# A change to a kernel

A Trainium2 kernel in Tile for eight cores. Each change is traced through the code before it is run; then its result is given, and at the end why.

## The inputs

From the reference program:

~~~python
D_MODEL = 2048
BATCH = 1
SEQ = 256
DEPTH = 1
A_HEADS = 8
A_HEAD_DIM = 128
A_WIDTH = A_HEADS * A_HEAD_DIM
MOBA_BLOCK = 256
MOBA_TOPK = 3
MOBA_QBLOCK = 64
R_HEADS = 4
R_QK_DIM = 256
R_V_DIM = 512
R_QK_WIDTH = R_HEADS * R_QK_DIM
R_V_WIDTH = R_HEADS * R_V_DIM
R_CHUNK = 256
_FF_RAW = -(-8 * D_MODEL // 3)
D_FF = -(-_FF_RAW // 256) * 256
EPS = 1e-6
SEQ_ALIGN = 256
kernel_name = "moba_retention_gated_hybrid"
_drawn_inputs = setup_float32
def setup_float32(seed: int = 0) -> dict:
    key = jax.random.key(0)
    ks = jax.random.split(key, 12)
    _, in_cols = _split_points()
    f32 = jnp.float32
    def w(k, shape, fan_in):
        return jax.random.normal(k, shape, f32) * (fan_in ** -0.5)
    def gain(k, shape):
        return 1.0 + 0.02 * jax.random.normal(k, shape, f32)
    return {
        "x": jax.random.normal(ks[0], (BATCH, SEQ, D_MODEL), f32),
        "w_in": w(ks[1], (DEPTH, D_MODEL, in_cols), D_MODEL),
        "w_o_attn": w(ks[2], (DEPTH, A_WIDTH, D_MODEL), A_WIDTH),
        "w_o_ret": w(ks[3], (DEPTH, R_V_WIDTH, D_MODEL), R_V_WIDTH),
        "w_out": w(ks[4], (DEPTH, D_MODEL, D_MODEL), D_MODEL),
        "q_norm": gain(ks[5], (DEPTH, A_HEAD_DIM)),
        "k_norm": gain(ks[6], (DEPTH, A_HEAD_DIM)),
        "norm_mix": gain(ks[7], (DEPTH, D_MODEL)),
        "norm_ffn": gain(ks[8], (DEPTH, D_MODEL)),
        "w_ffn_in": w(ks[9], (DEPTH, D_MODEL, 2 * D_FF), D_MODEL),
        "w_ffn_out": w(ks[10], (DEPTH, D_FF, D_MODEL), D_FF),
    }
def setup_float32(seed=0):
    import zlib
    import numpy as np
    out = dict(_drawn_inputs(seed))
    spreads = {}
    factors = {'q_norm': 8.0, 'k_norm': 8.0, 'norm_mix': 3.675, 'norm_ffn': 4.09}
    for name, (base, spread) in spreads.items():
        noise = np.random.default_rng([zlib.crc32(name.encode()), seed]).standard_normal(out[name].shape)
        drawn = base * np.exp(spread * noise) if base else spread * noise
        out[name] = __import__('jax').numpy.asarray(drawn.astype(out[name].dtype))
    for name, factor in factors.items():
        out[name] = (out[name] * factor).astype(out[name].dtype)
    return out
def setup_inputs():
    return {k: jnp.asarray(v).astype(jnp.bfloat16) for k, v in setup_float32(0).items()}
~~~

## The kernel

This version passes the check below.

~~~python
import numpy as np
from concourse import mybir
import concourse.bass as bass
from concourse.libnrt import PhysicalAddress, get_dma_mask_from_physical, logical_to_physical_core_id
BF = mybir.dt.bfloat16
F32 = mybir.dt.float32
F16 = mybir.dt.float16
ACT = mybir.ActivationFunctionType
ALU = mybir.AluOpType
AX = mybir.AxisListType
EPS = 1e-6
G8 = [list(range(8))]
def input_shard_spec():
    ax = ("core_a", "core_b", "hbm")
    return {
        "w_o_attn": (None, None, ax),
        "w_o_ret": (None, None, ax),
        "w_out": (None, None, ax),
        "w_ffn_out": (None, None, ax),
        "norm_ffn": (None, ax),
    }
HS = 1.0 / 64
def _tables():
    c = np.arange(8)
    lg = np.log(1.0 - 2.0 ** (-5.0 - (c // 2)))
    row = np.stack([-(2.0 ** -(c + 1.0)), -lg, 128.0 * lg - np.log(16.0)], axis=1)
    return np.ascontiguousarray(np.broadcast_to(row[:, None, :], (8, 128, 3)).astype(np.float32))
def _phys(arm, rank):
    base = arm.logical - arm.logical % 8
    return PhysicalAddress.from_phys(logical_to_physical_core_id(base + rank, arm.node_id_4, trn_type="TRN2"))
def kernel(tc, ins, outs):
    nc = tc.nc
    out = outs[0][0]
    x = ins["x"][0]
    w_in = ins["w_in"][0].rearrange("(k p) n -> p k n", p=128)
    w_fi2 = ins["w_ffn_in"][0].rearrange("(k p) (s n) -> p k s n", p=128, s=2)
    w_oa = ins["w_o_attn"][0].rearrange("(k p) n -> p k n", p=128)
    w_or = ins["w_o_ret"][0].rearrange("(k p) n -> p k n", p=128)
    w_ot = ins["w_out"][0].rearrange("(k p) n -> p k n", p=128)
    w_fo = ins["w_ffn_out"][0]
    V, S, T, P = nc.vector, nc.scalar, nc.tensor, nc.gpsimd
    tab_d = nc.inline_tensor(_tables(), name="tab")
    pid = nc.sync.partition_id()
    with tc.sbuf_pool(name="sb", bufs=1) as sb, tc.psum_pool(name="ps", bufs=8) as pp, tc.manual_schedule():
        def st(shape, dt, name, tag=None):
            return sb.tile(shape, dt, name=name, tag=tag or name)
        cnt = [0]
        def bank(dt=F32):
            cnt[0] += 1
            return pp.tile([128, 512 if dt == F32 else 1024], dt, name=f"bk{cnt[0]}", tag="bk")
        QKp = st([128, 2, 512], BF, "qk_pair")
        SRb = st([128, 4], F32, "stat_pair")
        PRb = [st([128, 2, 384], F16, f"qkv_pair{t}") for t in range(2)]
        ORa = st([128, 8, 512], BF, "or_all")
        OAa = st([128, 8, 256], BF, "oa_all")
        MGa = [st([128, 8, 256], BF, f"mg_all{h}") for h in range(2)]
        X1a = st([128, 2, 8, 256], BF, "x1_all")
        SQa = st([128, 2, 8], F32, "sq_all")
        ACa = [st([128, 8, 256], BF, f"ac_all{t}") for t in range(6)]
        OUa = MGa
        allb = [QKp, SRb, *PRb, ORa, OAa, *MGa, X1a, SQa, *ACa]
        hist = []
        def after(d, i, why):
            tc.add_manual_dep(d.ins, i.ins.name,
                              mybir.DependencyInfo(mybir.DependencyClass.Sync, mybir.DependencyReason.DATA),
                              reason=why)
        def load(dst, src, gate=True, behind=None, depth=4):
            d = nc.sync.dma_start(out=dst, in_=src)
            if gate and len(hist) >= depth:
                after(d, hist[-depth], "keep the weight queue short")
            if behind is not None:
                after(d, behind, "leave the queue to the exchange")
            hist.append(d)
            return d
        vecs = st([16, 128], BF, "vecs")
        vec2 = st([4, 128], BF, "vec2")
        idf = st([128, 128], F32, "idf")
        S.dma_start(out=vecs[:], in_=ins["norm_mix"][0].rearrange("(a b) -> a b", b=128))
        P.memset(idf[:], 0.0)
        P.affine_select(out=idf[:], in_=idf[:], compare_op=ALU.not_equal, fill=1.0, base=0, pattern=[[-1, 128]],
                        channel_multiplier=1)
        oneb = st([128, 128], BF, "oneb")
        P.memset(oneb[:], 1.0)
        mh = st([128, 8], F32, "mh")
        P.memset(mh[:], -0.5)
        rel = st([128, 256], F32, "rel")
        P.iota(rel[:], pattern=[[-1, 256]], base=128, channel_multiplier=1, allow_small_or_imprecise_dtypes=True)
        P.dma_start(out=vec2[0:2, :], in_=ins["norm_ffn"][0].rearrange("(a b) -> a b", b=128))
        P.dma_start(out=vec2[2:3, :], in_=ins["q_norm"][:, :])
        P.dma_start(out=vec2[3:4, :], in_=ins["k_norm"][:, :])
        xv = x.rearrange("(t p) c -> p t c", p=128)
        wqk, wvr = [], []
        xs = st([128, 2, 2048], BF, "xs")
        def load_x(q):
            c = slice(q * 512, (q + 1) * 512)
            if q == 1:
                S.dma_start(out=xs[:, :, c], in_=xv[:, :, c])
            else:
                load(xs[:, :, c], xv[:, :, c], gate=False)
        cst = st([128, 3], F32, "cst")
        load_x(0)
        load_x(1)
        for q in range(4):
            w = st([128, 2, 4, 256], BF, f"wqk{q}")
            load(w[:, 0], w_in[:, 4 * q:4 * q + 4, bass.ds((pid % 2) * 1024 + (pid // 2) * 256 + 3072, 256)], gate=q > 1)
            if 0 < q < 3:
                load_x(q + 1)
            load(w[:, 1], w_in[:, 4 * q:4 * q + 4, bass.ds(pid * 256 + 5120, 256)], gate=q > 1)
            if q == 1:
                nc.sync.dma_start(out=cst[:], in_=tab_d[bass.ds(pid, 1), :, :].rearrange("o p f -> p (o f)"))
            wqk.append(w[:, 0])
            wvr.append(w[:, 1])
        def load_half(src_fn, name, n, k0=0, ks=8, tag=None):
            w = st([128, ks, n], BF, name, tag)
            for j in range(0, ks, 4):
                load(w[:, j:j + 4, :], src_fn(k0 + j, 4))
            return w
        def win(base, n):
            return lambda k0, ks: w_in[:, k0:k0 + ks, bass.ds(pid * n + base, n)]
        w8 = []
        for i in range(3):
            w = st([128, 8, 256], BF, f"w8{i}")
            w8.append(w)
        for j in range(0, 8, 4):
            for i in range(3):
                load(w8[i][:, j:j + 4, :], w_in[:, bass.ds((pid % 2) * 8 + j, 4), bass.ds((pid // 2) * 256 + 1024 * i, 256)])
        wgr = [load_half(win(7168, 256), f"wgr{i}", 256, 8 * i) for i in range(2)]
        wga = [load_half(win(9216, 256), f"wga{i}", 256, 8 * i) for i in range(2)]
        wgt = [load_half(win(11264, 256), f"wgt{i}", 256, 8 * i) for i in range(2)]
        wor = [load_half(lambda k0, ks: w_or[:, k0:k0 + ks, :], f"wor{i}", 256, 8 * i) for i in range(2)]
        woa = load_half(lambda k0, ks: w_oa[:, k0:k0 + ks, :], "woa", 256, 0, 8)
        xown = st([128, 2, 256], BF, "xown")
        wot = [st([128, 8, 256], BF, f"wot{i}", f"wgr{i}") for i in range(2)]
        def load_ot(j, behind=None):
            load(wot[j // 2][:, j % 2 * 4:j % 2 * 4 + 4, :], w_ot[:, 4 * j:4 * j + 4, :], behind=behind)
        for j in range(3):
            load_ot(j)
        wfi = []
        nfi = [0]
        def load_fi(n, behind=None):
            while n > 0:
                q, k, u = nfi[0] // 4, nfi[0] // 2 % 2, nfi[0] % 2
                if k == 0 and u == 0:
                    wfi.append(st([128, 2, 1408], BF, f"wfi{q}",
                                  ("wqk0", "wqk1", "wqk2", "wqk3", "wga0", "wga1", "wgt0", "wgt1")[q]))
                m = 2 if u == 0 and n > 1 else 1
                load(wfi[q][:, k, u * 704:(u + m) * 704].rearrange("p (s n) -> p s n", s=m),
                     w_fi2[:, 2 * q + k, u:u + m, bass.ds(pid * 704, 704)], behind=behind, depth=3)
                nfi[0] += m
                n -= m
        wz = st([128, 512], BF, "wz", "sqjunk")
        V.memset(wz[:], 0.0)
        wb = bank()
        for i in range(5):
            T.matmul(wb[:], wz[:, 0:128], wz[:], start=True, stop=True)
        actw = st([128, 1], F32, "actw")
        S.activation(actw[:], wz[:, 0:1], ACT.Tanh)
        idb = st([128, 128], BF, "idb")
        V.tensor_copy(idb[:], idf[:])
        gv = st([128, 16], F32, "gv")
        pidv = nc.vector.partition_id()
        par8 = (pidv % 2) * 8
        with tc.collective(replica_groups=G8, shared_outs=[b[:] for b in allb], sems=21) as cc:
            semi = iter(cc.sems)
            def gather(dst, src):
                sem = next(semi)
                inc = cc.remote_dma_broadcast_einops(dst, src, remote_sem=sem, repeat="R p f -> S p R f")
                cc.wait_inc(sem, inc, acquire=[dst])
            def to_pair(buf, dst_of, src, both):
                sem = next(semi)
                for arm in tc.SwitchCoreId([mybir.EngineType.Pool], n=512):
                    rk = arm.logical % 8
                    to = [_phys(arm, rk ^ 1)] + ([_phys(arm, rk)] if both else [])
                    d = dst_of(rk)
                    dsts = [bass.Dst(d, rid=p.rid, pnc=p.pnc, write_sem=sem.sem) for p in to]
                    kw = dict(dsts=dsts) if both else dict(dst=dsts[0])
                    cc.remote_dma_fused([bass.RemoteDMATransfer(dma_engine_mask=0xffff, src=src, **kw)])
                cc.wait_inc(sem, 32 if both else 16, acquire=[buf])
            sq = st([128, 512], BF, "sqjunk")
            ssx = st([128, 2, 4], F32, "ssx")
            hT = st([128, 16, 256], F16, "hT")
            acc = [bank() for _ in range(4)]
            def x_in(q):
                bv = [bank(BF)[:, 0:512].rearrange("p (k t) -> p k t", k=2) for _ in range(2)]
                for kk in range(4):
                    if q == 0 and kk == 2:
                        pv = bank(BF)
                        T.transpose(pv[:, 0:16], vecs[:, :], idb[0:16, 0:16])
                        V.tensor_scalar(gv[:], pv[:, 0:16], HS, None, ALU.mult)
                    for t in range(2):
                        T.transpose(bv[kk // 2][:, kk % 2, t * 128:(t + 1) * 128],
                                    xs[:, t, (4 * q + kk) * 128:(4 * q + kk + 1) * 128], idb[:])
                V.tensor_tensor(hT[:, 4 * q:4 * q + 2, :], bv[0],
                                gv[:, 4 * q:4 * q + 2].unsqueeze(2).to_broadcast([128, 2, 256]), ALU.mult)
                for kk in range(2, 4):
                    S.activation(hT[:, 4 * q + kk, :], bv[1][:, kk - 2, :], ACT.Copy,
                                 scale=gv[:, 4 * q + kk:4 * q + kk + 1])
            def x_mm(q):
                for e in range(4):
                    for kk in range(4):
                        kt = 4 * q + kk
                        f = dict(start=kt == 0, stop=kt == 15)
                        if e < 2:
                            T.matmul(acc[e][:, 0:256], wqk[q][:, kk, e * 128:(e + 1) * 128], hT[:, kt, :], **f)
                        else:
                            T.matmul(acc[e][:, 0:256], hT[:, kt, (e - 2) * 128:(e - 1) * 128], wvr[q][:, kk, :], **f)
            def x_sq(q):
                for t in range(2):
                    S.activation(sq[:], xs[:, t, q * 512:(q + 1) * 512], ACT.Square, accum_out=ssx[:, t, q:q + 1])
            x_in(0)
            for q in range(4):
                if q < 3:
                    x_in(q + 1)
                x_mm(q)
                x_sq(q)
            hO = st([128, 8, 256], F16, "hO")
            for i in range(2):
                V.tensor_copy(hO[:, 4 * i:4 * i + 4, :], hT[:, bass.ds(par8 + 4 * i, 4), :])
            V.tensor_copy(xown[:], xs[:, :, bass.ds(pidv * 256, 256)])
            r = st([128, 2], F32, "r")
            r0 = st([128, 2], F32, "r0")
            rr2 = st([128, 2], F32, "rr2")
            rh = st([128, 2], F32, "rh")
            dg = st([128, 2, 2, 128], BF, "dg")
            V.tensor_reduce(r0[:], ssx[:], AX.X, ALU.add)
            V.tensor_scalar(r0[:], r0[:], 1.0 / 2048, EPS, ALU.mult, ALU.add)
            P.tensor_tensor(r[:], r0[:], mh[:, 0:2], ALU.pow)
            qko = st([128, 512], BF, "qko")
            V.tensor_copy(qko[:, 0:256], acc[0][:, 0:256])
            S.activation(qko[:, 256:512], acc[1][:, 0:256], ACT.Copy)
            to_pair(QKp[:], lambda rk: QKp[:, rk % 2, :], qko[:], True)
            V.tensor_scalar(r[:], r[:], 1.0 / HS, None, ALU.mult)
            V.tensor_tensor(rr2[:], r[:], r[:], ALU.mult)
            vr = [st([128, 256], BF, f"vr{t}") for t in range(2)]
            for t in range(2):
                S.activation(vr[t][:], acc[2 + t][:, 0:256], ACT.Copy, scale=rr2[:, t:t + 1])
            idh = st([128, 128], F16, "idh")
            V.tensor_copy(idh[:], idf[:])
            id2 = st([128, 128], BF, "id2")
            V.tensor_scalar(id2[:], idf[:], 2.0, None, ALU.mult)
            V.tensor_scalar(rh[:], r[:], 0.5, None, ALU.mult)
            def diag(dst, col, t):
                V.tensor_scalar(dst[:, 0, t, :], idf[:], col, None, ALU.mult)
                V.scalar_tensor_tensor(dst[:, 1, t, :], idf[:], col, dst[:, 0, t, :], ALU.mult, ALU.subtract)
            def spread(b, src):
                for i in range(2):
                    T.matmul(b[:, 0:256], oneb[:], src[:, i].rearrange("p t f -> p (t f)"), start=i == 0, stop=i == 1)
            for t in range(2):
                diag(dg, r[:, t:t + 1], t)
            dmask = st([128, 256], F32, "dmask")
            alb = st([128, 256], F32, "alb")
            S.activation(dmask[:], rel[:], ACT.Exp, bias=cst[:, 2:3], scale=cst[:, 1:2])
            P.affine_select(out=dmask[:], in_=dmask[:], compare_op=ALU.is_ge, fill=0.0, base=0, pattern=[[1, 256]],
                            channel_multiplier=-1)
            P.tensor_scalar(alb[:], rel[:], cst[:, 0:1], None, ALU.mult)
            P.affine_select(out=alb[:], in_=alb[:], compare_op=ALU.is_ge, fill=-1e30, base=128, pattern=[[-1, 256]],
                            channel_multiplier=1)
            def pair_sum(t, src):
                sem = next(semi)
                for arm in tc.SwitchCoreId([mybir.EngineType.Pool], n=512):
                    rk = arm.logical % 8
                    tr_ = []
                    for slot, to, mask in ((1, rk ^ 1, 0x00ff), (0, rk, 0xff00)):
                        p = _phys(arm, to)
                        tr_.append(bass.RemoteDMATransfer(
                            dma_engine_mask=mask, src=src[:, to % 2].rearrange("p a b -> p (a b)"),
                            dst=bass.Dst(PRb[t][:, slot, :], rid=p.rid, pnc=p.pnc, write_sem=sem.sem)))
                    cc.remote_dma_fused(tr_)
                cc.wait_inc(sem, 16, acquire=[PRb[t][:]])
            def qkv(t, mid=None):
                bq, bv_ = bank(), bank()
                for kt in range(8):
                    if kt == 4 and mid is not None:
                        mid()
                    lh = hO[:, kt, t * 128:(t + 1) * 128]
                    for i in range(2):
                        T.matmul(bq[:, i * 256:(i + 1) * 256], lh, w8[i][:, kt, :],
                                 start=kt == 0 and i == 0, stop=kt == 7 and i == 1)
                    T.matmul(bv_[:, 0:256], lh, w8[2][:, kt, :], start=kt == 0, stop=kt == 7)
                part = st([128, 2, 3, 128], F16, f"part{t}")
                V.tensor_scalar(part[:, :, 0:2, :], bq[:].rearrange("p (i a f) -> p a i f", i=2, a=2),
                                r[:, t:t + 1], None, ALU.mult)
                S.activation(part[:, :, 2, :], bv_[:, 0:256].rearrange("p (a f) -> p a f", a=2), ACT.Copy,
                             scale=r[:, t:t + 1])
                pair_sum(t, part)
            inn = []
            def inner():
                for j in range(2):
                    b = bank()
                    n = 256 - 128 * j
                    for e in range(2):
                        T.matmul(b[:, 0:n], QKp[:, 1, e * 256 + j * 128:e * 256 + (j + 1) * 128],
                                 QKp[:, 0, e * 256 + j * 128:e * 256 + 256], start=e == 0, stop=e == 1)
                    s_ = st([128, n], BF, f"inn{j}")
                    V.tensor_tensor(s_[:], b[:, 0:n], dmask[:, 0:n], ALU.mult)
                    inn.append(s_)
            rka = st([128, 2, 2], F32, "rka")
            ssa = st([128, 2, 2], F32, "ssa")
            sqa = st([128, 128], F32, "sqa")
            qf = [st([128, 256], F32, f"qf{t}", f"thg{t}") for t in range(2)]
            qh = [st([128, 256], F16, f"qh{t}") for t in range(2)]
            va = [st([128, 128], BF, f"va{t}") for t in range(2)]
            def an_sum(t):
                V.tensor_tensor(qf[t][:], PRb[t][:, 0, 0:256], PRb[t][:, 1, 0:256], ALU.add)
                for i in range(2):
                    S.activation(sqa[:], qf[t][:, i * 128:(i + 1) * 128], ACT.Square, accum_out=ssa[:, t, i:i + 1])
            def an_pow(t):
                V.tensor_scalar(rka[:, t, :], ssa[:, t, :], 1.0 / 128, EPS, ALU.mult, ALU.add)
                P.tensor_tensor(rka[:, t, :], rka[:, t, :], mh[:, 0:2], ALU.pow)
            def an_scale(t):
                V.tensor_scalar(qh[t][:, 0:128], qf[t][:, 0:128], rka[:, t, 0:1], None, ALU.mult)
                S.activation(qh[t][:, 128:256], qf[t][:, 128:256], ACT.Copy, scale=rka[:, t, 1:2])
            def an_v(t):
                P.tensor_tensor(va[t][:], PRb[t][:, 0, 256:384], PRb[t][:, 1, 256:384], ALU.add)
            sg = [st([128, 256], F32, f"sg{t}") for t in range(2)]
            gb = [None, None]
            def hs(kt, t=None):
                return hT[:, kt, :] if t is None else hT[:, kt, t * 128:(t + 1) * 128]
            def g_r(t, k0=0, k1=16):
                if k0 == 0:
                    gb[t] = bank()
                for kt in range(k0, k1):
                    T.matmul(gb[t][:, 0:256], hs(kt, t), wgr[kt // 8][:, kt % 8, :], start=kt == 0, stop=kt == 15)
            thg = [None, None]
            def g_th(t):
                thg[t] = st([128, 256], F32, f"th{t}", f"gs{t}")
                S.activation(thg[t][:], gb[t][:, 0:256], ACT.Tanh, scale=rh[:, t:t + 1])
            def g_sg(t):
                V.scalar_tensor_tensor(sg[t][:], thg[t][:], 1.0, gb[t][:, 0:256], ALU.add, ALU.mult)
            ta = st([128, 2, 256], F32, "ta")
            tr = st([128, 2, 256], F32, "tr")
            gbank = {}
            def gate_mm(w, ct, k0=0, k1=16):
                key = (id(w), ct)
                if key not in gbank:
                    gbank[key] = bank()
                for kt in range(k0, k1):
                    T.matmul(gbank[key][:, 0:256], w[kt // 8][:, kt % 8, ct * 128:(ct + 1) * 128], hs(kt),
                             start=kt == 0, stop=kt == 15)
            def gate_ev(w, dst, ct):
                t_ = st([128, 256], F32, "gtmp", tag="gtmp")
                V.tensor_tensor(t_[:], gbank[id(w), ct][:, 0:256], rB[:], ALU.mult)
                S.activation(dst[:, ct, :], t_[:], ACT.Tanh, scale=0.5)
            gqk = st([128, 1], F32, "gqk")
            gvh = st([128, 2], F32, "gvh")
            qkT = st([128, 2, 2, 128], F16, "qkT")
            def qk_T():
                ptb = [bank(F16), bank(F16)]
                for i in range(2):
                    for t in range(2):
                        T.transpose(ptb[i][:, t * 128:(t + 1) * 128], qh[t][:, i * 128:(i + 1) * 128], idh[:])
                V.tensor_scalar(qkT[:, 0].rearrange("p t f -> p (t f)"), ptb[0][:, 0:256], gqk[:], None, ALU.mult)
                S.activation(qkT[:, 1].rearrange("p t f -> p (t f)"), ptb[1][:, 0:256], ACT.Copy)
            scb = [None]
            pe = [None, None]
            nmx = st([128, 2], F32, "nmx")
            sme = st([128, 2], F32, "sme")
            def scores(t):
                if t == 0:
                    scb[0] = bank()
                n = 128 + 128 * t
                T.matmul(scb[0][:, 128 * t:128 * t + n], qkT[:, 0, t, :],
                         qkT[:, 1, 0:t + 1, :].rearrange("p a b -> p (a b)"), start=True, stop=True)
            def smax(t):
                n = 128 + 128 * t
                s_ = st([128, n], F32, f"s{t}")
                V.tensor_tensor(s_[:], scb[0][:, 128 * t:128 * t + n], alb[:, 256 - n:256], ALU.add)
                V.tensor_reduce(nmx[:, t:t + 1], s_[:], AX.X, ALU.max)
                V.tensor_scalar(nmx[:, t:t + 1], nmx[:, t:t + 1], -1.0, None, ALU.mult)
                pe[t] = st([128, n], F16, f"p{t}")
                S.activation(pe[t][:], s_[:], ACT.Exp, bias=nmx[:, t:t + 1], accum_out=sme[:, t:t + 1])
            def snorm(t):
                V.reciprocal(sme[:, t:t + 1], sme[:, t:t + 1])
                V.tensor_scalar(pe[t][:], pe[t][:], sme[:, t:t + 1], None, ALU.mult)
            def load_ft():
                wft = st([128, 4, 256], BF, "wft", "xs")
                tail = w_fo.rearrange("(j s q) n -> s q j n", j=4, s=2)
                for s in range(2):
                    load(wft[64 * s:64 * s + 64, :, :], tail[s, 640:704, :, :])
                return wft
            qkv(0)
            inner()
            pv2 = bank(BF)
            T.transpose(pv2[:, 0:4], vec2[:, :], idb[0:4, 0:4])
            rb = bank()
            spread(rb, dg)
            rB = st([128, 256], F32, "rB")
            S.activation(rB[:], rb[:, 0:256], ACT.Copy)
            gv2 = st([128, 4], F32, "gv2")
            V.tensor_copy(gv2[:], pv2[:, 0:4])
            V.tensor_scalar(gqk[:], gv2[:, 2:3], gv2[:, 3:4], 128.0 ** -0.5, ALU.mult, ALU.mult)
            V.tensor_scalar(gvh[:], gv2[:, 0:2], 0.5, None, ALU.mult)
            y = bank()
            bst = st([128, 2, 6], F32, "bst")
            sta = st([128, 2, 2], F32, "sta")
            def ret_y():
                T.matmul(y[:, 0:256], inn[0][:, 0:128], vr[0][:], start=True, stop=True)
                T.matmul(y[:, 256:512], inn[0][:, 128:256], vr[0][:], start=True, stop=False)
                T.matmul(y[:, 256:512], inn[1][:], vr[1][:], start=False, stop=True)
                for t in range(2):
                    V.bn_stats(bst[:, t, :], y[:, t * 256:(t + 1) * 256])
                for t in range(2):
                    V.bn_aggr(sta[:, t, :], bst[:, t, :])
                to_pair(SRb[:], lambda rk: SRb[:], sta[:].rearrange("p a b -> p (a b)"), False)
                an_sum(0)
            qkv(1, ret_y)
            an_pow(0)
            an_v(0)
            an_scale(0)
            g_r(0)
            g_r(1)
            g_th(0)
            var = st([128, 2], F32, "var")
            s2 = st([128, 2], F32, "s2")
            nm = st([128, 2], F32, "nm")
            df = st([128, 4], F32, "df")
            sm = st([128, 2, 2], F32, "sm")
            V.tensor_tensor(df[:], sta[:].rearrange("p a b -> p (a b)"), SRb[:], ALU.subtract)
            V.tensor_tensor(sm[:].rearrange("p a b -> p (a b)"), sta[:].rearrange("p a b -> p (a b)"), SRb[:], ALU.add)
            dm = df[:].rearrange("p (t s) -> p t s", s=2)[:, :, 0]
            V.tensor_tensor(var[:], dm, dm, ALU.mult)
            V.scalar_tensor_tensor(var[:], var[:], 0.5, sm[:, :, 1], ALU.mult, ALU.add)
            V.scalar_tensor_tensor(var[:], var[:], 0.5, rr2[:], ALU.mult, ALU.mult)
            V.tensor_scalar(var[:], var[:], EPS, None, ALU.add)
            P.tensor_tensor(s2[:], var[:], mh[:, 0:2], ALU.pow)
            an_sum(1)
            an_pow(1)
            an_v(1)
            V.scalar_tensor_tensor(s2[:], s2[:], 0.5, rr2[:], ALU.mult, ALU.mult)
            V.scalar_tensor_tensor(nm[:], sm[:, :, 0], -0.5, s2[:], ALU.mult, ALU.mult)
            g_sg(0)
            z = [st([128, 256], F32, f"z{t}", f"zz{t}") for t in range(2)]
            orr = [st([128, 256], BF, f"orr{t}") for t in range(2)]
            def ret_z(t):
                S.activation(z[t][:], y[:, t * 256:(t + 1) * 256], ACT.Identity, bias=nm[:, t:t + 1],
                             scale=s2[:, t:t + 1])
            g_th(1)
            ret_z(0)
            an_scale(1)
            ret_z(1)
            g_sg(1)
            P.tensor_tensor(orr[0][:], z[0][:], sg[0][:], ALU.mult)
            V.tensor_tensor(orr[1][:], z[1][:], sg[1][:], ALU.mult)
            gate_mm(wga, 0, 0, 12)
            qk_T()
            gate_mm(wga, 0, 12, 16)
            po = [bank(BF), bank(BF)]
            gate_mm(wga, 1, 0, 3)
            for t in range(2):
                for e in range(2):
                    T.transpose(po[e][:, t * 128:(t + 1) * 128], orr[t][:, e * 128:(e + 1) * 128], idb[:])
            orb = st([128, 512], BF, "orb")
            V.tensor_copy(orb[:, 0:256], po[0][:, 0:256])
            S.activation(orb[:, 256:512], po[1][:, 0:256], ACT.Copy)
            gather(ORa[:], orb[:])
            scores(0)
            scores(1)
            smax(0)
            smax(1)
            gate_ev(wga, ta, 0)
            snorm(0)
            snorm(1)
            gate_mm(wga, 1, 3, 16)
            gate_mm(wgt, 0, 0, 10)
            ptp = bank(F16)
            T.transpose(ptp[:, 0:128], pe[0][:], idh[:])
            T.transpose(ptp[:, 128:256], pe[1][:, 0:128], idh[:])
            T.transpose(ptp[:, 256:384], pe[1][:, 128:256], idh[:])
            pT = st([128, 384], F16, "pT")
            V.tensor_copy(pT[:], ptp[:, 0:384])
            gate_mm(wgt, 0, 10, 13)
            oT = bank()
            T.matmul(oT[:, 0:256], va[0][:], pT[:, 0:256], start=True, stop=False)
            T.matmul(oT[:, 128:256], va[1][:], pT[:, 256:384], start=False, stop=True)
            oab = st([128, 256], BF, "oab")
            last = V.tensor_copy(oab[:], oT[:, 0:256])
            gather(OAa[:], oab[:])
            load_ot(3, behind=last)
            gate_ev(wga, ta, 1)
            gate_mm(wgt, 0, 13, 16)
            gate_ev(wgt, tr, 0)
            gate_mm(wgt, 1)
            gate_ev(wgt, tr, 1)
            wft = load_ft()
            load_fi(2)
            def oproj(h):
                bA, bR = [bank(), bank()], bank()
                t2 = st([128, 2, 128], F32, f"m2{h}", "s1")
                m = st([128, 2, 128], BF, f"mg{h}")
                hsl = slice(h * 128, (h + 1) * 128)
                for ct in range(2):
                    c = slice(ct * 128, (ct + 1) * 128)
                    for k in range(16):
                        o0 = (k % 2) * 256 + h * 128
                        T.matmul(bR[:, c], wor[k // 8][:, k % 8, c], ORa[:, k // 2, o0:o0 + 128],
                                 start=k == 0, stop=k == 15)
                V.scalar_tensor_tensor(t2[:], tr[:, :, hsl], 1.0, bR[:, 0:256].rearrange("p (c f) -> p c f", c=2),
                                       ALU.add, ALU.mult)
                t1 = st([128, 2, 128], F32, f"m1{h}", "gtmp")
                for ct in range(2):
                    c = slice(ct * 128, (ct + 1) * 128)
                    for k in range(8):
                        T.matmul(bA[ct][:, 0:128], woa[:, k, c], OAa[:, k, hsl], start=k == 0, stop=k == 7)
                    V.scalar_tensor_tensor(t1[:, ct, :], ta[:, ct, hsl], 1.0, bA[ct][:, 0:128], ALU.add, ALU.mult)
                    last = V.tensor_tensor(m[:, ct, :], t1[:, ct, :], t2[:, ct, :], ALU.add)
                gather(MGa[h][:], m[:].rearrange("p c f -> p (c f)"))
                load_fi(3 if h == 0 else 1, behind=last)
            x1T = []
            s1q = []
            def wout(h):
                b = [bank()[:, 0:128] for _ in range(2)]
                for ct in range(2):
                    T.matmul(b[ct], xown[:, h, ct * 128:(ct + 1) * 128], id2[:], start=True, stop=False)
                for ct in range(2):
                    for k in range(16):
                        T.matmul(b[ct], wot[k // 8][:, k % 8, ct * 128:(ct + 1) * 128],
                                 MGa[h][:, k // 2, (k % 2) * 128:(k % 2 + 1) * 128], start=False, stop=k == 15)
                g_ = st([128, 256], BF, f"xg{h}")
                S.activation(g_[:, 0:128], b[0], ACT.Copy, scale=gvh[:, 0:1])
                last = V.tensor_scalar(g_[:, 128:256], b[1], gvh[:, 1:2], None, ALU.mult)
                gather(X1a[:, h], g_[:])
                load_fi(2, behind=last)
                s_ = st([128, 256], BF, f"sq1{h}")
                for ct in range(2):
                    S.activation(s_[:, ct * 128:(ct + 1) * 128], b[ct], ACT.Square, scale=0.5)
                x_ = st([128, 256], BF, f"x1T{h}")
                for ct in range(2):
                    V.tensor_scalar(x_[:, ct * 128:(ct + 1) * 128], b[ct], 0.5, None, ALU.mult)
                x1T.append(x_)
                s1q.append(s_)
            x1t = []
            def x1tok(h):
                b = bank(BF)
                for ct in range(2):
                    T.transpose(b[:, ct * 128:(ct + 1) * 128], x1T[h][:, ct * 128:(ct + 1) * 128], idb[:])
                x_ = st([128, 256], BF, f"x1t{h}")
                S.activation(x_[:], b[:, 0:256], ACT.Copy)
                x1t.append(x_)
            def ssq1(h):
                b = bank()
                for ct in range(2):
                    T.matmul(b[:, 0:1], s1q[h][:, ct * 128:(ct + 1) * 128], oneb[:, 0:1], start=ct == 0, stop=ct == 1)
                c_ = st([128, 1], F32, f"sqc{h}")
                V.tensor_copy(c_[:], b[:, 0:1])
                gather(SQa[:, h, :].unsqueeze(2), c_[:])
            c2 = st([128, 2], F32, "c2")
            d2 = st([128, 2, 2, 128], BF, "d2")
            def r2col():
                V.tensor_reduce(c2[:], SQa[:], AX.X, ALU.add)
                V.tensor_scalar(c2[:], c2[:], 1.0 / 2048, EPS, ALU.mult, ALU.add)
                P.tensor_tensor(c2[:], c2[:], mh[:, 0:2], ALU.pow)
                for h in range(2):
                    diag(d2, c2[:, h:h + 1], h)
            r2f = st([128, 256], F32, "r2f")
            osc = st([128, 2], F32, "osc")
            def r2mm():
                b = bank()
                spread(b, d2)
                S.activation(r2f[:], b[:, 0:256], ACT.Copy)
                V.scalar_tensor_tensor(osc[:], c2[:], 0.5, c2[:], ALU.mult, ALU.mult)
            fb = []
            G, U = 0, 1
            KM = 10
            def where(t, gu):
                if gu == G:
                    return t, 0
                return (5, 256) if t == 4 else (t + 1, 256)
            def fi(kt, h0, h1, segs):
                wt = wfi[kt // 2][:, kt % 2, :]
                rhs = X1a[:, h0:h1, kt // 2, (kt % 2) * 128:(kt % 2 + 1) * 128]
                for t, gu in segs:
                    c = 640 if t == 5 else (t * 128 if gu == G else 768 + t * 128)
                    bk, o = where(t, gu)
                    first = (t, gu) in ((5, G), (0, G)) or (gu == U and t < 4)
                    lastp = (t, gu) == (4, U) or (gu == G and t < 5)
                    T.matmul(fb[bk][:, o + h0 * 128:o + h1 * 128], wt[:, c:c + 128], rhs,
                             start=kt == 0 and h0 == 0 and first, stop=kt == 15 and lastp)
            SEG = [(5, G), (4, U), (0, G), (0, U), (1, G), (1, U), (2, G), (2, U), (3, G), (3, U), (4, G)]
            acs = [st([128, 256], BF, f"acs{t}") for t in range(6)]
            gsb, thb = {}, {}
            def glu_a(t, n=128):
                gsb[t] = st([128, 256], F32, "gs", tag=f"gs{t % 2}")
                thb[t] = st([128, 256], F32, "th", tag=f"us{t % 2}")
                V.tensor_tensor(gsb[t][0:n, :], fb[t][0:n, 0:256], r2f[0:n, :], ALU.mult)
                S.activation(thb[t][0:n, :], gsb[t][0:n, :], ACT.Tanh, scale=0.5)
            def glu_b(t, n=128):
                V.scalar_tensor_tensor(gsb[t][0:n, :], thb[t][0:n, :], 1.0, fb[t][0:n, 0:256], ALU.add, ALU.mult)
            def glu_c(t):
                if t == 5:
                    parts = [(0, 5, 256, 64)]
                else:
                    parts = [(0, t, 256, 64) if t else (0, 5, 0, 64), (64, *where(t, U), 0)]
                for p0, ub, o, q0 in parts:
                    V.tensor_tensor(acs[t][p0:p0 + 64, :], gsb[t][p0:p0 + 64, :], fb[ub][q0:q0 + 64, o:o + 256], ALU.mult)
                n = 64 if t == 5 else 128
                gather(ACa[t][0:n], acs[t][0:n, :])
            wfo = []
            def load_fo():
                for q in range(4):
                    w = st([128, 10, 256], BF, f"wfo{q}", ("w80", "w81", "w82", "woa")[q])
                    for r_ in range(2):
                        rr = 2 * q + r_
                        load(w[:, 5 * r_:5 * r_ + 5, :],
                             w_fo[rr * 704:rr * 704 + 640, :].rearrange("(k p) n -> p k n", p=128), depth=4)
                    wfo.append(w)
            ob = {}
            def ffn_out(h, ts, c0=0, c1=256):
                hsl = slice(h * 128, (h + 1) * 128)
                for t in ts:
                    if t == 5:
                        for j in range(4):
                            T.matmul(ob[h, c0][:, 0:c1 - c0], ACa[5][:, 2 * j, hsl], wft[:, j, c0:c1], start=j == 0, stop=False)
                    else:
                        for rk in range(8):
                            T.matmul(ob[h, c0][:, 0:c1 - c0], ACa[t][:, rk, hsl], wfo[rk // 2][:, 5 * (rk % 2) + t, c0:c1],
                                     start=False, stop=t == 4 and rk == 7)
            def finish(h, c0=0, c1=256):
                o = OUa[h][:, 0, c0:c1]
                V.scalar_tensor_tensor(o, ob[h, c0][:, 0:c1 - c0], osc[:, h:h + 1], x1t[h][:, c0:c1], ALU.mult, ALU.add)
                sem = next(semi)
                for arm in tc.SwitchCoreId([mybir.EngineType.Pool], n=512):
                    rk = arm.logical % 8
                    p = _phys(arm, 0)
                    if rk:
                        mask = get_dma_mask_from_physical(arm.pa.phys, p.phys)
                        cc.remote_dma_fused([bass.RemoteDMATransfer(
                            dma_engine_mask=mask, src=o,
                            dst=bass.Dst(OUa[h][:, rk, c0:c1], rid=p.rid, pnc=p.pnc, write_sem=sem.sem))])
                    else:
                        n = sum(bin(get_dma_mask_from_physical(_phys(arm, k).phys, p.phys)).count("1")
                                for k in range(1, 8))
                        cc.wait_inc(sem, n, acquire=[OUa[h][:, 1:8, c0:c1]])
            def store(h):
                nc.sync.dma_start(out=out[h * 128:(h + 1) * 128, :].rearrange("p (r f) -> p r f", r=8), in_=OUa[h][:])
            oproj(0)
            oproj(1)
            wout(0)
            wout(1)
            load_fi(22)
            load_fo()
            ssq1(0)
            x1tok(0)
            fb.extend(bank() for _ in range(6))
            for kt in range(2):
                fi(kt, 0, 1, SEG)
            ssq1(1)
            x1tok(1)
            r2col()
            for kt in range(2, 4):
                fi(kt, 0, 1, SEG)
            for kt in range(4):
                fi(kt, 1, 2, SEG)
            for kt in range(4, 6):
                fi(kt, 0, 2, SEG)
            r2mm()
            for kt in range(6, KM):
                fi(kt, 0, 2, SEG)
            def fin(t, gu):
                for kt in range(KM, 16):
                    fi(kt, 0, 2, [(t, gu)])
            fin(5, G)
            fin(4, U)
            glu_a(5, 64)
            glu_b(5, 64)
            glu_c(5)
            for t in range(5):
                fin(t, G)
                glu_a(t)
                if t > 0:
                    glu_c(t - 1)
                if t == 3:
                    tl = ACa[5][:].rearrange("p (j s) f -> p j s f", s=2)
                    V.tensor_copy(tl[64:128, :, 0, :], tl[0:64, :, 1, :])
                glu_b(t)
                if t < 4:
                    fin(t, U)
            glu_c(4)
            for key in ((0, 0), (1, 0), (1, 128)):
                ob[key] = bank()
            for t in (5, 0, 1):
                ffn_out(0, (t,))
                for c in (0, 128):
                    ffn_out(1, (t,), c, c + 128)
            ffn_out(0, (2, 3, 4))
            finish(0)
            store(0)
            for c in (0, 128):
                ffn_out(1, (2, 3, 4), c, c + 128)
                finish(1, c, c + 128)
            store(1)
~~~

## The check

Each version is built for the chip and then run in the instruction-level simulator with its race detector on. The run must end, and the outputs must be finite and agree with the reference within bounds. A version can fail by a data race, a semaphore race, a deadlock, NaN or inf, wrong values, a read of memory that it has not written, or a refusal by the build. The simulator fills memory that was never written with NaN and refuses most reads of bytes that still belong to an earlier tile. Tile gives a tile its slot at its first write; tiles of one tag take their slots in the order in which the code first writes them, while other ready work may be reordered; a deadlock over slots is found when the kernel is built.

## Change 1, to the kernel above

~~~diff
--- before.py
+++ after.py
@@ -137,7 +137,7 @@
             load_ot(j)
         wfi = []
         nfi = [0]
-        def load_fi(n, behind=None):
+        def load_fi(n, behind=None, depth=4):
             while n > 0:
                 q, k, u = nfi[0] // 4, nfi[0] // 2 % 2, nfi[0] % 2
                 if k == 0 and u == 0:
@@ -145,7 +145,7 @@
                                   ("wqk0", "wqk1", "wqk2", "wqk3", "wga0", "wga1", "wgt0", "wgt1")[q]))
                 m = 2 if u == 0 and n > 1 else 1
                 load(wfi[q][:, k, u * 704:(u + m) * 704].rearrange("p (s n) -> p s n", s=m),
-                     w_fi2[:, 2 * q + k, u:u + m, bass.ds(pid * 704, 704)], behind=behind, depth=3)
+                     w_fi2[:, 2 * q + k, u:u + m, bass.ds(pid * 704, 704)], behind=behind, depth=depth)
                 nfi[0] += m
                 n -= m
         wz = st([128, 512], BF, "wz", "sqjunk")
@@ -160,7 +160,7 @@
         gv = st([128, 16], F32, "gv")
         pidv = nc.vector.partition_id()
         par8 = (pidv % 2) * 8
-        with tc.collective(replica_groups=G8, shared_outs=[b[:] for b in allb], sems=21) as cc:
+        with tc.collective(replica_groups=G8, shared_outs=[b[:] for b in allb], sems=22) as cc:
             semi = iter(cc.sems)
             def gather(dst, src):
                 sem = next(semi)
@@ -372,12 +372,10 @@
             def snorm(t):
                 V.reciprocal(sme[:, t:t + 1], sme[:, t:t + 1])
                 V.tensor_scalar(pe[t][:], pe[t][:], sme[:, t:t + 1], None, ALU.mult)
-            def load_ft():
-                wft = st([128, 4, 256], BF, "wft", "xs")
-                tail = w_fo.rearrange("(j s q) n -> s q j n", j=4, s=2)
-                for s in range(2):
-                    load(wft[64 * s:64 * s + 64, :, :], tail[s, 640:704, :, :])
-                return wft
+            wft = st([128, 4, 256], BF, "wft", "xs")
+            tail = w_fo.rearrange("(j s q) n -> s q j n", j=4, s=2)
+            def load_ft(s, behind=None):
+                load(wft[64 * s:64 * s + 64, :, :], tail[s, 640:704, :, :], behind=behind)
             qkv(0)
             inner()
             pv2 = bank(BF)
@@ -481,8 +479,8 @@
             gate_ev(wgt, tr, 0)
             gate_mm(wgt, 1)
             gate_ev(wgt, tr, 1)
-            wft = load_ft()
             load_fi(2)
+            load_ft(0)
             def oproj(h):
                 bA, bR = [bank(), bank()], bank()
                 t2 = st([128, 2, 128], F32, f"m2{h}", "s1")
@@ -520,6 +518,8 @@
                 last = V.tensor_scalar(g_[:, 128:256], b[1], gvh[:, 1:2], None, ALU.mult)
                 gather(X1a[:, h], g_[:])
                 load_fi(2, behind=last)
+                if h == 0:
+                    load_ft(1, behind=last)
                 s_ = st([128, 256], BF, f"sq1{h}")
                 for ct in range(2):
                     S.activation(s_[:, ct * 128:(ct + 1) * 128], b[ct], ACT.Square, scale=0.5)
@@ -636,7 +636,7 @@
             oproj(1)
             wout(0)
             wout(1)
-            load_fi(22)
+            load_fi(32 - nfi[0], depth=3)
             load_fo()
             ssq1(0)
             x1tok(0)
@@ -675,16 +675,25 @@
                 if t < 4:
                     fin(t, U)
             glu_c(4)
-            for key in ((0, 0), (1, 0), (1, 128)):
-                ob[key] = bank()
-            for t in (5, 0, 1):
-                ffn_out(0, (t,))
-                for c in (0, 128):
-                    ffn_out(1, (t,), c, c + 128)
-            ffn_out(0, (2, 3, 4))
-            finish(0)
+            HV = (0, 128)
+            for h in range(2):
+                for c in HV:
+                    ob[h, c] = bank()
+            def fo(h, ts, cs=HV):
+                for t in ts:
+                    for c in cs:
+                        ffn_out(h, (t,), c, c + 128)
+            for t in (5, 0):
+                for h in range(2):
+                    fo(h, (t,))
+            fo(0, (1, 2, 3))
+            fo(1, (1,), (0,))
+            for c in HV:
+                fo(0, (4,), (c,))
+                finish(0, c, c + 128)
             store(0)
-            for c in (0, 128):
-                ffn_out(1, (2, 3, 4), c, c + 128)
+            fo(1, (1,), (128,))
+            for c in HV:
+                fo(1, (2, 3, 4), (c,))
                 finish(1, c, c + 128)
             store(1)
~~~

### Trace

1. The diff in order, without judgement.
- `load_fi` takes `depth=4` instead of a fixed 3. It touches the gates on weight loads into `wfi0..7`.
- `sems=21` becomes 22.
- `wft` (tag "xs") and `tail` are now made at definition time. `load_ft(s)` loads one 64-partition half.
- `load_fi(2)` now comes before `load_ft(0)`.
- `wout(0)` gains `load_ft(1, behind=last)`.
- `load_fi(22)` becomes `load_fi(32 - nfi[0], depth=3)`.
- In the tail, `ob` has four banks of 128 columns instead of three. The matmul order changes, and `finish(0)` becomes two half-width calls.

2. Gate depth. `load` does `after(d, hist[-depth], ...)`. With depth 4 an early fi load waits for the load four back instead of three back. Could the removed wait have protected data? The gate's own reason is "keep the weight queue short", and each load writes its own tile or slice. Reuse of tag `wqk0` by `wfi0` is ordered by Tile's slot release, which depends on every accessor of `wqk0`, the `x_mm(0)` matmuls included. Readers in `fi` are ordered after the DMA by Tile's tracked dependences. A DMA gated on an older DMA points backwards, and `tc.manual_schedule()` already keeps these loads in that order on the sync queue, so the gates add no cycle here.

3. Count of fi pieces, run by hand.
- `load_fi(2)`: nfi=0, u=0, m=2, giving 2.
- `oproj(0)` asks for 3: m=2 gives 4, then n=1 forces m=1, giving 5.
- `oproj(1)` asks for 1: u=1, m=1, giving 6.
- `wout(0)` gives 8 and `wout(1)` gives 10.
- `32 - nfi[0]` is 22, the old constant. The last piece ends at 32, so q runs 0..7 and the tag tuple of eight entries is not overrun.

Every `wfi[kt//2]` with kt up to 15 exists before `fi(0,...)` runs.

4. `wft` under tag "xs". Does making the tile before `qkv(0)` take the slot from `xs` too early? The slot is taken at the first write, which is `load_ft(0)` after the gates. The accessors of `xs` are its loads, the transposes in `x_in`, the `x_sq` activations and the `xown` copy. All stand earlier in the code than `wft = st(...)`, so the release waits for them and nothing reads `xs` afterwards. The size is 4·256·2 = 2048 bytes against 2·2048·2 = 8192 for `xs`, so space does not grow.

5. Who writes the bytes of `wft`? `load_ft(0)` writes partitions 0..63 with `tail[0, 640:704]`, shape [64, 4, 256]. `load_ft(1)` writes 64..127 with `tail[1, 640:704]`. The second is called in `wout` only when h == 0, hence exactly once, and `wout(0)` is called. The first read is `wft[:, j, c0:c1]` in `ffn_out` for t=5, traced much later. All 128 partitions are therefore written, and Tile orders the matmul after both DMAs.

6. Does `behind=last` on `load_ft(1)` close a circle? There `last` is the vector `tensor_scalar` into `g_[:, 128:256]`, which needs the `wout(0)` matmuls, `wot` and `MGa[0]`. The last `wot` load, `load_ot(3)`, is queued before `load_fi(2)`. The `oproj` loads ahead in the sync queue wait for `oproj` results, and those need only `wor`, `woa` and the gathers. No load needed by `wout(0)` sits behind `load_ft(1)`, so that queue advances.

7. Semaphore count. `QKp` takes 1, `pair_sum` 2, `SRb` 1, ORa and OAa 2, MGa 2, X1a 2, SQa 2, ACa 6. That is 18. `finish` is now called four times, giving 22. The old total was 18+3=21, so the iterator neither runs out nor leaves one over. Each call has its own semaphore, so the two halves of h=0 cannot satisfy each other's wait.

8. PSUM banks. The pool has 8 slots and `fb` holds 6. `ob[0,0]` and `ob[0,128]` can use two free slots, while `ob[1,0]` and `ob[1,128]` need slots from `fb`. Can the PE wait for a bank whose reader waits for the PE? The last reads of `fb` are in `glu_c(4)`, reading `fb[4]` rows 0..63 at offset 256 and `fb[5]` at offset 256. All the `fin` matmuls they need precede the `ob` matmuls on the PE. The vector engine reaches them without any `ob` result, so the banks are freed.

9. Accumulation. Each `ob[h,c]` is its own bank, so the Trainium skill's warning that a second `first_mm` clears an open group's bits in one bank × quadrant is not triggered. The four trips for t=5 begin each bank with j=0, `start=True`.
- h=0: both halves receive 5, 0, 1, 2, 3, then 4.
- h=1, c=0: 5, 0, 1, then 2, 3, 4.
- h=1, c=128: 5, 0, then 1 after `store(0)`, then 2, 3, 4.

Each has every t once, t=4 last, and `stop` at rk 7. No block is skipped or doubled.

10. Bank conflict. `finish(0, 0, 128)` reads `ob[0,0]` on the vector engine while the PE may write `ob[0,128]` for t=4. These are different banks, and the Trainium skill says different banks do not collide. The read follows the last matmul of its own bank by a tracked dependence.

11. The exchange of h=0 in halves. `o = OUa[0][:, 0, c0:c1]` is written locally, and ranks 1..7 send it to `OUa[0][:, rk, c0:c1]` on core 0. The wait acquires `[:, 1:8, c0:c1]`. `store(0)` follows both halves and reads all eight slots, so it depends on both acquires and both vector writes. The regions of the two halves are disjoint in columns.

12. `OUa` is `MGa`: could a peer land while core 0 still reads `MGa[0]` in `wout(0)`? A peer's half needs t=4, which needs core 0's `ACa[4]` slice. Core 0 produces that after `X1a` from its own `wout` matmuls had been gathered and consumed, so those reads are finished. On core 0 the wait in the first half needs only the peers' first halves, and no peer needs anything further from core 0. The waits resolve.

13. Names and operands. The new loop variables `h`, `c`, `t` do not shadow any value a closure reads: `r` and `sm` stay untouched. `fo` and `HV` are new. The vector op takes one PSUM tensor plus SBUF operands at width 128, with `x1t[h][:, c0:c1]` sliced to match.

14. Weighing. No fault was found. The riskiest new access is the split, later load of `wft` partitions 64..127, closed by `if h == 0: load_ft(1, behind=last)` standing ahead of every read. Next is the fourth bank, closed by `glu_c(4)` before the allocations. The forecast is that the version passes.

Verdict before the run: it passes the check (chance of passing: 92 in 100).

### Result

The version passed the check.

## Why change 1 passed

A near version read memory that it had not written, or went out of bounds:

~~~text
concourse.bass_interp.WorkerFailure: Worker process crashed during simulation: 1 (exit code 1), 2 (exit code 1), 5 (exit code 1), 6 (exit code 1), 7 (exit code 1), 8 (exit code 1)
Worker 1 raised RuntimeError: Attempt to read data for sbuf tensor wfi7_3012 (id: 147) accessed memory that's partially uninitialized
(The other workers' errors are in this exception's `raised`, and on stderr.)
~~~

From that version to this one:

~~~diff
--- before.py
+++ after.py
@@ -637,5 +637,5 @@
             wout(0)
             wout(1)
-            load_fi(21, depth=3)
+            load_fi(32 - nfi[0], depth=3)
             load_fo()
             ssq1(0)
~~~

The easiest place to break was the count of `w_ffn_in` pieces. `wfi` has eight tiles with two k rows and two halves each, so 32 pieces of 704 columns. Before the changed line the calls ask for 2, 3, 1, 2 and 2, and `nfi[0]` stands at 10. `load_fi(32 - nfi[0], depth=3)` therefore asks for 22 and ends at 32 whatever the earlier calls took.

The near version asked for 21 and ended at 31. The 31st request is piece 30: q=7, k=1, u=0 with n=1, so `m = 2 if u == 0 and n > 1 else 1` gives one half. Columns 704 to 1407 of `wfi7[:, 1]` were never written. `fi(15, ...)` reads `wt[:, c:c + 128]` there, first in `fin(5, G)` at c = 640, where columns 704 to 767 are unwritten. The message names `wfi7` as partially uninitialized, which fits; the column range is derived from the code, not printed in the message. The deciding rule, that a read of never-written memory is refused, comes from the check's text and the message.

The other moved load is safe too: `load_ft(0)` and, once, `load_ft(1, behind=last)` fill both halves of `wft` before `ffn_out` reads it.

The trace in hindsight. The forecast was right. Step 3 decided it: 2, 5, 6, 8, 10, then 22 more to 32. Step 1 reaches too far with `wfi0..7`: the new depth applies only to pieces 0 to 9, in `wfi0`, `wfi1` and half of `wfi2`, because the last call keeps `depth=3`. Step 6 is false where it says the `oproj` results need only `wor`, `woa` and the gathers: they also need `ta` and `tr`, hence `wga` and `wgt`, whose loads are queued earlier, so its conclusion holds. Step 8 names the wrong rows: for t=4 the entry `(0, t, 256, 64)` has q0 = 64, so `glu_c(4)` reads rows 64..127 of `fb[4]` and rows 0..63 of `fb[5]`; its conclusion on the banks holds. Step 12 treats waits as things that resolve; `cc.wait_inc` executes nothing by default and orders later accesses of the `acquire=` buffers, so `store(0)` waits. Step 12's "no peer needs anything further from core 0" stands. Step 7's 22 recounts correctly. The pass settles, for the simulator, the doubts on banks in step 8 and on `wft` in step 5; the chip is not run.

To carry over. When a change reorders or rephrases piecewise loads, add up the pieces over every call and compare with the tile's full extent, the last half piece included, before its first reader.
